# A change to a kernel

A Trainium2 kernel in Tile for eight cores. Each change is traced through the code before it is run; then its result is given, and at the end why.

## The inputs

From the reference program:

~~~python
D_MODEL = 2048
BATCH = 1
SEQ = 256
DEPTH = 1
CTX_LEN = 256
GRID_W = 64
RW_HEAD = 64
RW_WIDTH = D_MODEL // 2
RW_HEADS = RW_WIDTH // RW_HEAD
DECAY_LORA = 64
AAA_LORA = 64
CONV_W = 3
GN_EPS = 64e-5
MLA_HEADS = 8
QK_NOPE = 128
QK_ROPE = 64
QK_DIM = QK_NOPE + QK_ROPE
V_HEAD = 128
MLA_WIDTH = MLA_HEADS * V_HEAD
Q_LORA = 512
KV_LORA = 256
ROPE_BASE = 10000.0
Q_BLOCK = 128
EPS = 1e-6
IN_WIDTHS = (3 * RW_WIDTH,
             RW_WIDTH,
             2 * DECAY_LORA,
             2 * AAA_LORA,
             Q_LORA,
             KV_LORA,
             QK_ROPE,
             MLA_WIDTH,
             2 * D_MODEL)
IN_WIDTH = sum(IN_WIDTHS)
kernel_name = "hybrid_rwkv7_mla_prefix_dit_block"
f32 = jnp.float32
_drawn_inputs = setup_float32
def setup_float32(seed: int = 0) -> dict:
    key = jax.random.key(0)
    ks = iter(jax.random.split(key, 32))
    nrm = lambda shape, s: jax.random.normal(next(ks), shape, f32) * s
    D = D_MODEL
    conv_centre = jnp.array([0.0, 1.0, 0.0], f32)[None, :, None]
    return {
        "x": nrm((BATCH, SEQ, D), 1.0),
        "c": nrm((BATCH, D), 1.0),
        "ctx": nrm((BATCH, CTX_LEN, D), 1.0),
        "c_ctx": nrm((D,), 1.0),
        "norm_w": 1.0 + nrm((DEPTH, D), 0.05),
        "w_mod": nrm((DEPTH, D, 3 * D), 0.5 * D ** -0.5),
        "b_mod": nrm((DEPTH, 3 * D), 0.01),
        "w_in": nrm((DEPTH, D, IN_WIDTH), D ** -0.5),
        "conv_rkv": conv_centre + nrm((DEPTH, CONV_W, 3 * RW_WIDTH), 0.2),
        "w0": jax.random.uniform(next(ks), (DEPTH, 2, RW_WIDTH), f32, -4.0, 1.0),
        "w_decay_up": nrm((DEPTH, 2, DECAY_LORA, RW_WIDTH), 0.1 * DECAY_LORA ** -0.5),
        "a0": nrm((DEPTH, 2, RW_WIDTH), 0.5),
        "w_a_up": nrm((DEPTH, 2, AAA_LORA, RW_WIDTH), 0.5 * AAA_LORA ** -0.5),
        "k_k": 0.85 + nrm((DEPTH, RW_WIDTH), 0.05),
        "k_a": 1.0 + nrm((DEPTH, RW_WIDTH), 0.05),
        "r_k": nrm((DEPTH, RW_HEADS, RW_HEAD), 0.1),
        "ln_x_w": 1.0 + nrm((DEPTH, RW_WIDTH), 0.05),
        "ln_x_b": nrm((DEPTH, RW_WIDTH), 0.01),
        "q_norm_w": 1.0 + nrm((DEPTH, Q_LORA), 0.05),
        "w_uq": nrm((DEPTH, Q_LORA, MLA_HEADS * QK_DIM), Q_LORA ** -0.5),
        "kv_norm_w": 1.0 + nrm((DEPTH, KV_LORA), 0.05),
        "w_ukv": nrm((DEPTH, KV_LORA, MLA_HEADS * (QK_NOPE + V_HEAD)), KV_LORA ** -0.5),
        "q_gain": 1.0 + nrm((DEPTH, QK_DIM), 0.05),
        "k_gain": 1.0 + nrm((DEPTH, QK_DIM), 0.05),
        "w_branch_rwkv": nrm((DEPTH, RW_WIDTH, D), RW_WIDTH ** -0.5),
        "w_branch_mla": nrm((DEPTH, MLA_WIDTH, D), MLA_WIDTH ** -0.5),
        "w_out": nrm((DEPTH, D, D), D ** -0.5),
    }
def setup_float32(seed=0):
    import zlib
    import numpy as np
    out = dict(_drawn_inputs(seed))
    spreads = {}
    factors = {'c_ctx': 2.721,
     'norm_w': 3.056,
     'b_mod': 6.903,
     'w_decay_up': 64.0,
     'k_k': 200.0,
     'k_a': 5.99,
     'ln_x_w': 189.801,
     'ln_x_b': 200.0,
     'q_norm_w': 33.243,
     'w_uq': 6.361,
     'kv_norm_w': 34.882,
     'q_gain': 34.015,
     'k_gain': 34.458}
    for name, (base, spread) in spreads.items():
        noise = np.random.default_rng([zlib.crc32(name.encode()), seed]).standard_normal(out[name].shape)
        drawn = base * np.exp(spread * noise) if base else spread * noise
        out[name] = __import__('jax').numpy.asarray(drawn.astype(out[name].dtype))
    for name, factor in factors.items():
        out[name] = (out[name] * factor).astype(out[name].dtype)
    return out
def setup_inputs():
    return {k: jnp.asarray(v).astype(jnp.bfloat16) for k, v in setup_float32(0).items()}
~~~

## The kernel

This version passes the check below. Parts that the changes do not touch are left out, as marked.

~~~python
import numpy as np
import ml_dtypes
import concourse.bass as bass
import concourse.tile as tile
from concourse import mybir
ALL = ("core_a", "core_b", "hbm")
DUMP = None
def input_shard_spec():
    return {
        "w0": (None, None, ALL),
        "w_decay_up": (None, None, None, ALL),
        "a0": (None, None, ALL),
# ... lines 13 to 37 left out
    bf = np.concatenate([c.astype(np.float32) for c in cols], 1).astype(ml_dtypes.bfloat16)
# ... lines 39 to 55 left out
def kernel(tc, ins, outs):
    nc = tc.nc
    bf = mybir.dt.bfloat16
# ... lines 59 to 61 left out
    OP = mybir.AluOpType
    V, A, G, T = nc.vector, nc.scalar, nc.gpsimd, nc.tensor
# ... lines 64 to 91 left out
    def after(inst, other, sync=True):
        tc.add_manual_dep(
            inst.ins, other.ins.name,
            mybir.DependencyInfo(
                mybir.DependencyClass.Sync if sync else mybir.DependencyClass.NoSync, mybir.DependencyReason.DATA
            ),
            reason="order",
        )
    cpool = tc.tile_pool(name="const", bufs=1)
    wpool = tc.tile_pool(name="wts", bufs=1)
    mpool = tc.tile_pool(name="main", bufs=1)
    pspool = tc.tile_pool(name="ps", bufs=1, space=bass.MemoryType.PSUM)
    ET = mybir.EngineType
    manual = tc.manual_schedule(engines={ET.PE, ET.DVE, ET.Activation})
    with cpool as cp, wpool as wp, mpool as mp, pspool as pp, manual:
        def ps(shape, dt=f32, tag="rw"):
            return pp.tile(shape, dt, tag=tag, bufs={"rw": 2, "rd": 2, "pj": 2, "ml": 2}[tag], name=tag)
# ... lines 109 to 112 left out
        A.dma_start(out=rowsA[0:16, :], in_=ins["c"][0].rearrange("(r f) -> r f", f=128))
        A.dma_start(out=rowsA[16:32, :], in_=ins["c_ctx"][:].rearrange("(r f) -> r f", f=128))
        cb = cp.tile([128, cb_np.shape[1]], bf, name="cb")
        cbt = nc.inline_tensor(cb_np, name="cbt")
        A.dma_start(out=cb[:], in_=cbt[:, :])
        cf = cp.tile([128, 128], f32, name="cf")
        A.dma_start(out=cf[:], in_=nc.inline_tensor(cf_np, name="cft")[:, :])
        identf = cf[:]
        ident, LE, LT, GE, GT, HB = [cb[:, i * 128:(i + 1) * 128] for i in range(6)]
        Ipk, I64, B2 = cb[:, 768:800], cb[:, 800:864], cb[:, 864:866]
        ONES = cb[:, 866:867]
        HC, B264 = cb[:, 868:996], cb[:, 996:998]
        early = tc.tile_pool(name="early", bufs=1)
# ... lines 126 to 145 left out
        G.dma_start(out=rowsN[9:25, :], in_=ins["norm_w"][0].rearrange("(r f) -> r f", f=128))
# ... lines 147 to 149 left out
        ones = cp.tile([128, 128], bf, name="ones")
# ... lines 151 to 154 left out
        G.dma_start(out=rows8[2:6, :], in_=ins["q_norm_w"][0].rearrange("(r f) -> r f", f=128))
        G.dma_start(out=rows8[6:8, :], in_=ins["kv_norm_w"][0].rearrange("(r f) -> r f", f=128))
        G.dma_start(out=oneh[:], in_=cbt[0:8, bass.ds(pid, 1)])
        w0row = mp.tile([128, 2, 128], bf, name="w0row")
        wdu = wp.tile([128, 2, 128], bf, name="wdu")
        wau = wp.tile([128, 2, 128], bf, name="wau")
        epsg = cp.tile([128, 1], f32, name="epsg")
# ... lines 162 to 164 left out
        G.memset(wau[:], 0.0)
        DTb = cp.tile([128, 2, 8, 128], bf, name="DTb")
        D = cp.tile([128, 2, 8, 32], bf, name="D")
# ... lines 168 to 170 left out
        SP.dma_start(out=rowsB[2:3, :], in_=ins["r_k"][0].rearrange("h n -> (h n)").unsqueeze(0))
# ... lines 172 to 175 left out
        def wload(name, n, off, step, gate=None, tag=None, parts=2, free=0):
            t = wp.tile([128, 16, n], bf, name=name, tag=tag or name)
            m = 16 // parts
            for hf in range(parts):
# ... lines 180 to 184 left out
                if gate is not None and hf >= free:
                    after(i, gate)
            return t
        pr = ps([128, 32], bf, "ml")
# ... lines 189 to 192 left out
        A.activation(thc[:], colA[:], AF.Tanh, scale=0.5)
# ... lines 194 to 202 left out
        for b in (0, 2, 3):
            A.activation(xsq[:], xs[:, b, :], AF.Square, accum_out=ss[:, b:b + 1])
        V.tensor_tensor_reduce(xsq2[:], xs[:, 1, :], xs[:, 1, :], 1.0, 0.0, OP.mult, OP.add, accum_out=ss[:, 1:2])
        nlast = {}
        def newton(st):
            v = ss[:, 2 * st:2 * st + 2]
            V.tensor_scalar(v, v, 1.0 / 2048, 1e-6, OP.mult, OP.add)
            nlast[st] = rsqrt(mp, rs[:, 2 * st:2 * st + 2], v, 2, f"rx{st}", eng=G if st else V)
        def rsbc(st):
            prb = ps([128, 256], f32, "ml")
            for b2 in range(2):
                T.matmul(
                    prb[:, b2 * 128:b2 * 128 + 128], rs[:, 2 * st + b2:2 * st + b2 + 1].to_broadcast([128, 128]),
# ... lines 216 to 221 left out
        def xtrans(b, gs=(0, 1)):
            for g in gs:
                pt = ps([128, 8, 128], bf, ("rw", "rd", "pj", "rw")[b])
# ... lines 225 to 228 left out
        def xevac(b, g, rsb):
            dst = xT[:, 8 * g:8 * g + 8, b * 128:b * 128 + 128]
            b2 = b % 2
            rb = rsb[:, b2 * 128:b2 * 128 + 128].unsqueeze(1).to_broadcast([128, 8, 128])
            if b2 and g:
                xr = ep.tile([128, 8, 128], bf, tag="xr", bufs=2, name="xr")
                A.copy(xr[:], pts[b, g][:])
                nlast['xe'] = G.tensor_tensor(dst, xr[:], rb, OP.mult)
                after(nlast['xe'], nlast[1], sync=False)
            else:
                V.tensor_tensor(dst, pts[b, g][:], rb, OP.mult)
        pmod = ps([128, 4, 2], f32, "ml")
# ... lines 241 to 251 left out
        def warm(n):
            pwarm = ps([128, 512], f32, "ml")
            for _ in range(n):
# ... lines 255 to 268 left out
        prn = ps([128, 29], bf, "rd")
# ... lines 270 to 277 left out
        lastm = V.tensor_tensor(
            modv[:].rearrange("p (j c) -> p j c", c=2), pmod[:],
            colN[:, 25:29].unsqueeze(2).to_broadcast([128, 4, 2]), OP.add,
# ... lines 281 to 283 left out
        pr2 = ps([128, 7], bf, "ml")
        T.transpose(pr2[:], rowsB[:], cb[0:7, 0:7])
        psc = ps([128, 1], f32, "ml")
# ... lines 287 to 293 left out
        for j in range(9):
            A.activation(dconv[:, j, :], ident, AF.Copy, scale=colN[:, j:j + 1])
        w_lo = wload("w_lo", 128, 4096, 128, lastm, parts=4, free=2)
        w_k = wload("w_k", 128, 1024, 128, lastm)
        for d in range(2):
            after(SP.dma_start(out=wdu[64 * d:64 * d + 64, d, :], in_=ins["w_decay_up"][0, d]), lastm)
            after(SP.dma_start(out=wau[64 * d:64 * d + 64, d, :], in_=ins["w_a_up"][0, d]), lastm)
        hT = mp.tile([128, 16, 512], bf, name="hT", tag="hT")
        warm(10)
        xevac(2, 1, rsb1)
        kk_c, ka_c, rk_c, lnw_c, lnb_c = [colB[:, i:i + 1] for i in range(5)]
        mav = modA[:].rearrange("p r (j c) -> p r j c", c=2)
        g1 = mp.tile([128, 2, 16], f32, name="g1")
        sh = mp.tile([128, 2, 16], f32, name="sh")
        for c in range(2):
            V.scalar_tensor_tensor(
                g1[:, c, :].rearrange("p (r b) -> p r b", b=2), mav[:, :, 2:4, c], 1.0,
                colN[:, 9:25].rearrange("p (r b) -> p r b", b=2), OP.add, OP.mult,
            )
            V.tensor_copy(sh[:, c, :].rearrange("p (r b) -> p r b", b=2), mav[:, :, 0:2, c])
        def modulate(c, kts=range(16)):
            for kt in kts:
                h = hT[:, kt, 256 * c:256 * c + 256]
                hi = xT[:, kt, 256 * c:256 * c + 256]
                e = ("VAGVAGVAGVAGVAGV", "GVAGVAVGAVGAVGAV")[c][kt]
                if e == "A":
                    A.activation(h, hi, AF.Identity, bias=sh[:, c, kt:kt + 1], scale=g1[:, c, kt:kt + 1])
                else:
                    nlast["md" if e == "G" else "mv"] = (G if e == "G" else V).tensor_scalar(
                        h, hi, g1[:, c, kt:kt + 1], sh[:, c, kt:kt + 1], OP.mult, OP.add
                    )
        def proj(dst, w, c, kts=range(16)):
            cs = slice(256 * c, 256 * c + 256)
            for kt in kts:
                T.matmul(dst[:, cs], w[:, kt, :], hT[:, kt, cs], start=kt == 0, stop=kt == 15)
        lo = mp.tile([128, 512], bf, name="lo")
        loA = mp.tile([128, 8, 512], bf, name="loA", tag="loA")
        pl = ps([128, 512], f32, "rw")
# ... lines 332 to 366 stand in the diff
            T.matmul(plss[:, b:b + 1], losq[:, b * 128:b * 128 + 128], ONES, start=True, stop=True)
        lss = mp.tile([128, 4], f32, name="lss")
        lssA = mp.tile([128, 8, 4], f32, name="lssA")
        lastls = V.tensor_copy(lss[:], plss[:])
        broadcast(lssA[:], lss[:], "lss")
        w_v = wload("w_v", 128, 2048, 128, lastlo)
        cm = cp.tile([128, 5, 2, 32], mybir.dt.uint8, name="cm")
        after(SP.dma_start(
            out=cm[:].rearrange("p a b c -> p (a b c)"), in_=nc.inline_tensor(cm_np, name="cmt")[:, :]
        ), lastls)
        wuq = wp.tile([128, 4, 192], bf, name="wuq")
        wukv = wp.tile([128, 2, 256], bf, name="wukv")
        after(SP.dma_start(out=wuq[:], in_=ins["w_uq"][0].rearrange("(kt p) n -> p kt n", p=128)), lastls)
        after(SP.dma_start(out=wukv[:], in_=ins["w_ukv"][0].rearrange("(kt p) n -> p kt n", p=128)), lastls)
        w_r = wload("w_r", 128, 0, 128, lastls)
        w_kr = wload("w_kr", 64, 5120, 0, lastls)
        gains = mp.tile([128, 2, 192], bf, name="gains")
        after(SP.dma_start(out=gains[:, 0, :], in_=ins["q_gain"][0].partition_broadcast(128)), lastls)
        after(SP.dma_start(out=gains[:, 1, :], in_=ins["k_gain"][0].partition_broadcast(128)), lastls)
        rope = cp.tile([128, 2, 2, 64], f32, name="rope")
        after(SP.dma_start(
            out=rope[:].rearrange("p a b c -> p (a b c)"), in_=nc.inline_tensor(rope_np, name="ropet")[:, :]
        ), lastls)
        w_zr = wload("w_zr", 128, 3072, 128, lastls)
        gb = mp.tile([128, 256], bf, name="gb")
        after(SP.dma_start(out=gb[:], in_=bm[bass.ds(pid * 256 + 4096, 256)].partition_broadcast(128)), lastls)
        w_zm = wload("w_zm", 128, 5184, 128, lastls, tag="w_v")
        w_gm = wload("w_gm", 256, 8256, 256, lastls)
        w_gr = wload("w_gr", 256, 6208, 256, lastls)
        wbm = wp.tile([128, 8, 256], bf, name="wbm", tag="w_lo")
        after(SP.dma_start(out=wbm[:], in_=ins["w_branch_mla"][0].rearrange("(kt p) n -> p kt n", p=128)), lastls)
        wbr = wp.tile([128, 8, 256], bf, name="wbr", tag="w_k")
        after(SP.dma_start(out=wbr[:], in_=ins["w_branch_rwkv"][0].rearrange("(kt p) n -> p kt n", p=128)), lastls)
        wo = wp.tile([128, 16, 256], bf, name="wo")
        after(SP.dma_start(out=wo[:], in_=ins["w_out"][0].rearrange("(kt p) n -> p kt n", p=128)), lastls)
        wg = wp.tile([128, 16, 256], bf, name="wg")
        after(SP.dma_start(out=wg[:], in_=w_mod[:, :, bass.ds(pid * 256 + 4096, 256)]), lastls)
        xres = mp.tile([128, 2, 256], bf, name="xres")
        after(SP.dma_start(
            out=xres[:], in_=ins["x"][0].rearrange("(b p) n -> p b n", p=128)[:, :, bass.ds(pid * 256, 256)]
        ), lastls)
        a0h = mp.tile([128, 2], f32, name="a0h")
        G.tensor_scalar(a0h[:], colB[:, 5:7], 0.5, None, OP.mult)
# ... lines 410 to 417 left out
        kT = lp.tile([128, 512], bf, name="kT", tag="kT")
        kx = lp.tile([128, 512], bf, name="kx", tag="kx")
        ksq = lp.tile([128, 512], bf, name="ksq", tag="ksq")
        kkn = lp.tile([128, 512], bf, name="kkn")
        twd = lp.tile([128, 512], bf, name="twd", tag="twd")
        lw = lp.tile([128, 4, 2, 128], bf, name="lw", tag="lw")
        kss = mp.tile([128, 8], f32, name="kss")
        krs = mp.tile([128, 8], f32, name="krs")
        krb = mp.tile([128, 8, 64], bf, name="krb")
        cst = -0.5 * float(np.exp(-0.5))
        puv = ps([128, 512], f32, "pj")
        pws = []
        def warm2(n):
            pwarm = ps([128, 512], f32, "pj")
            for _ in range(n):
                T.matmul(pwarm[:], ident, hT[:, 0, :], start=True, stop=True)
        def mk_pw(hb):
            pw = ps([128, 2, 256], f32, "ml" if hb else "rw")
            for b2 in range(2):
                b = 2 * hb + b2
                T.matmul(
                    pw[:, b2, :], twd[:, b * 128:b * 128 + 128], wdu[:].rearrange("p a c -> p (a c)"),
                    start=True, stop=False,
                )
                T.matmul(pw[:, b2, :], ones[:], w0row[:].rearrange("p a c -> p (a c)"), start=False, stop=True)
            thw = lp.tile([128, 512], f32, tag="thw", bufs=2, name="thw")
            A.activation(thw[:], pw[:].rearrange("p a c -> p (a c)"), AF.Tanh, scale=0.5)
            pws.append(thw)
        def mk_lw(hb):
            V.tensor_scalar(
# ... lines 448 to 478 stand in the diff
        bh = lp.tile([128, 2, 512], bf, name="bh")
        Kh = lp.tile([128, 2, 512], bf, name="Kh")
        rho = lp.tile([128, 2, 256], bf, name="rho")
        kms = lp.tile([128, 2, 256], bf, name="kms")
        PC = lp.tile([128, 4, 4, 2], bf, name="PC")
        vT = lp.tile([128, 512], bf, name="vT")
        rT = lp.tile([128, 256], bf, name="rT")
        keep = []
        allm = ((LT, LE, GT), (GT, GE, LT))
        def cum(d, i):
            pc = ps([128, 512], f32, ("rw", "rd", "ml")[i])
            for b in range(4):
                T.matmul(pc[:, b * 128:b * 128 + 128], lw[:, b, d, :], allm[d][i], start=True, stop=True)
            keep[d][0].append(pc)
        for d in range(2):
            E1 = lp.tile([128, 512], bf, tag="E1", bufs=2, name="E1")
            E2 = lp.tile([128, 256], bf, tag="E2", bufs=2, name="E2")
            E3 = lp.tile([128, 512], bf, tag="E3", bufs=2, name="E3")
            E4 = lp.tile([128, 512], bf, tag="E4", bufs=2, name="E4")
            bn = lp.tile([128, 512], bf, tag="bn", bufs=2, name="bn")
            km = lp.tile([128, 512], bf, tag="km", bufs=2, name="km")
            na = lp.tile([128, 512], bf, tag="na", bufs=2, name="na")
            fm = lp.tile([128, 512], bf, tag="fm", bufs=2, name="fm")
            V.tensor_scalar(na[:], thas[d][:], -0.5, -0.5, OP.mult, OP.add)
            keep.append(([], E2, E4, bn, km, fm, E3, E1, na))
        proj(puv, w_v, 0, range(0, 6))
        cum(0, 0)
        cum(0, 1)
        pkb = ps([128, 512], f32, "ml")
        for b in range(4):
            T.matmul(
                pkb[:, b * 128:b * 128 + 128], krb[:, 2 * b:2 * b + 2, :].rearrange("p a c -> p (a c)"), ident,
                start=True, stop=True,
            )
        V.tensor_tensor(kkn[:], kx[:], pkb[:], OP.mult)
# ... lines 514 to 523 stand in the diff
            A.activation(E3[:], pcs[1][:], AF.Exp, scale=-1.0)
            V.tensor_tensor(bn[:], na[:], kkn[:], OP.mult)
# ... lines 526 to 539 stand in the diff
            G.tensor_tensor(km[:], fm[:], kT[:], OP.mult)
            G.tensor_tensor(KK[:, d, :], km[:], E3[:], OP.mult)
        Rt = lp.tile([128, 2, 8, 128], bf, name="Rt", tag="Rt")
        bht = lp.tile([128, 8, 128], bf, name="bht", tag="thw", bufs=2)
        Kht = lp.tile([128, 8, 128], bf, name="Kht", tag="kap2")
        Vt = lp.tile([128, 4, 128], bf, name="Vt")
        NT = lp.tile([128, 2, 8, 128], bf, name="NT", tag="NT")
        AkT = lp.tile([128, 2, 8, 128], bf, name="AkT", tag="AkT")
        Bb = lp.tile([128, 2, 4, 128], bf, name="Bb", tag="lw")
        Bk = lp.tile([128, 2, 4, 128], bf, name="Bk", tag="thw", bufs=2)
        X = lp.tile([128, 2, 8, 32], bf, name="X")
        DT = lp.tile([128, 2, 8, 32], bf, name="DT")
        TR = lp.tile([128, 2, 8, 128], bf, name="TR")
        def tposes(src, tag="rw"):
            pt = ps([128, 8, 128], bf, tag)
            for b in range(4):
                for d in range(2):
                    T.transpose(pt[:, 2 * b + d, :], src[:, d, b * 128:b * 128 + 128], ident)
            return pt
        def amat(dst, lhs, rhs, h, half, mask, tag, pool=False):
            pm = ps([128, 2, 2, 128], f32, tag)
            for b2 in range(2):
                b = 2 * half + b2
                for d in range(2):
                    T.matmul(
                        pm[:, b2, d, :], lhs[64 * h:64 * h + 64, d, b * 128:b * 128 + 128],
                        rhs[64 * h:64 * h + 64, d, b * 128:b * 128 + 128], start=True, stop=True,
                    )
            dv = dst[:, h, 4 * half:4 * half + 4, :].rearrange("p (b d) c -> p b d c", d=2)
            mk = mask[:].unsqueeze(1).to_broadcast([128, 2, 2, 128])
            if pool:
                A.copy(dv, pm[:])
                pmask.append(G.tensor_tensor(dv, dv, mk, OP.mult))
            else:
                V.tensor_tensor(dv, pm[:], mk, OP.mult)
            return None
        def mlev(l):
            return cm[:, l].unsqueeze(1).to_broadcast([128, 4, 2, 32])
        def dview(h):
            return D[:, h].rearrange("p (b d) c -> p b d c", d=2)
        pxs = {}
        def st_px1(h, l):
            px = ps([128, 8, 32], f32, "rd")
            for s in range(8):
                T.matmul(px[:, s, :], NT[:, h, s, :], Ipk if l == 0 else D[:, h, s, :], start=True, stop=True)
            pxs[h] = px
        def st_dt(h):
            V.transpose(DT[:, h].rearrange("p s c -> p (s c)"), D[:, h].rearrange("p s c -> p (s c)"))
            for q in range(4):
                V.tensor_copy(
                    DTb[32 * q:32 * q + 32, h, :, 32 * q:32 * q + 32], DT[32 * q:32 * q + 32, h]
                )
        def st_pred(h, l):
            V.copy_predicated(dview(h), mlev(l), pxs[h][:].rearrange("p (b d) c -> p b d c", d=2))
        def st_px2(h):
            px = ps([128, 8, 32], f32, "rd")
            for s in range(8):
                T.matmul(px[:, s, :], DTb[:, h, s, :], X[:, h, s, :], start=True, stop=True)
            pxs[h] = px
        fills = []
        pur = ps([128, 512], f32, "pj")
        def f_r(part):
            return lambda: proj(pur, w_r, 0, range(4 * part, 4 * part + 4))
        def fill(n=1):
            for _ in range(n):
                if fills:
                    fills.pop(0)()
        def f_rt():
            ptk = tposes(kap)
            A.copy(Rt[:, :, :, 0:64], ptk[:].rearrange("p s (h c) -> p h s c", h=2))
        def f_vt():
            ptv = ps([128, 4, 128], bf, "rw")
            for b in range(4):
                T.transpose(ptv[:, b, :], vT[:, b * 128:b * 128 + 128], ident)
            A.copy(Vt[:], ptv[:])
        def f_ak(h, half):
            return lambda: amat(AkT, KK, kap, h, half, strict, "rw", True)
        def f_pak(h):
            def run():
                pak = ps([128, 8, 64], f32, "rw")
                for s in range(8):
                    T.matmul(
                        pak[:, s, :], AkT[:, h, s, :], Vt[:, s // 2, 64 * h:64 * h + 64], start=True, stop=True
                    )
                A.copy(Rt[:, h, :, 64:128], pak[:])
            return run
# ... lines 626 to 633 left out
        def f_q(b):
            def run():
                if b == 0:
                    st["q"] = ps([128, 2, 192], f32, "ml")
                for i in range(4):
                    T.matmul(
                        st["q"][:, b, :], loA[:, 2 + i, b * 128:b * 128 + 128], wuq[:, i, :],
                        start=i == 0, stop=i == 3,
                    )
                if b == 1:
                    A.copy(qraw[:], st["q"][:])
            return run
        def f_kv(b):
            def run():
                if b % 2 == 0:
                    st["kv"] = ps([128, 2, 256], f32, "ml")
                for i in range(2):
                    T.matmul(
                        st["kv"][:, b % 2, :], loA[:, 6 + i, b * 128:b * 128 + 128],
                        wukv[:, i, :], start=i == 0, stop=i == 1,
                    )
                if b % 2:
                    A.copy(kvraw[:, b - 1:b + 1, :], st["kv"][:])
            return run
        def f_kr(b):
            def run():
                if b == 0:
                    st["kr"] = ps([128, 4, 64], f32, "ml")
                for kt in range(16):
                    T.matmul(
                        st["kr"][:, b, :], hT[:, kt, b * 128:b * 128 + 128], w_kr[:, kt, :],
                        start=kt == 0, stop=kt == 15,
                    )
                if b == 3:
                    A.copy(krr[:], st["kr"][:])
            return run
        pmask = []
        def f_seq(*fs):
            def run():
                for f in fs:
                    f()
            return run
        def evac_u(pu, ub, S):
            A.copy(ub[:, :, 2:258], pu.rearrange("p (s t) -> p s t", s=S))
        def f_vconv():
            st["pv"] = conv(2, ub_v, 2, "pj")
        def f_vT():
            A.copy(vT[:], st["pv"])
        def f_rc():
            evac_u(pur[:, 0:256], ub_r, 1)
        def f_rconv():
# ... lines 685 to 709 stand in the diff
        def f_bh(d):
            def run():
                V.tensor_tensor(bh[:, d, :], keep[d][3][:], keep[d][2][:], OP.mult)
            return run
        def f_bht():
            ptb = tposes(bh, "rw")
            A.copy(bht[:], ptb[:])
# ... lines 717 to 729 stand in the diff
            st_px1(0, l)
            st_dt(0)
            st_x(0)
# ... lines 733 to 774 stand in the diff
                for s4 in range(4):
                    s = 4 * half + s4
# ... lines 777 to 786 stand in the diff
        for q in range(4):
            r = slice(32 * q, 32 * q + 32)
            for h in range(2):
                hh = slice(64 * h, 64 * h + 64)
                for s in range(8):
                    T.matmul(
                        pms[q][hh, s, :], TR[r, h, s, 0:64], bht[r, s, hh], start=True, stop=True,
                        tile_position=(32 * q, 64 * h),
                    )
            V.tensor_tensor(Mt[:, q], pms[q][:], Pd[q][:], OP.add)
        pbs = [ps([128, 8, 64], f32, ("rd", "rw")[q // 2]) for q in range(4)]
        for q in range(4):
            r = slice(32 * q, 32 * q + 32)
            for h in range(2):
                hh = slice(64 * h, 64 * h + 64)
                for s in range(8):
                    T.matmul(
                        pbs[q][hh, s, :], Kht[r, s, hh], Vt[r, s // 2, hh], start=True, stop=False,
                        tile_position=(32 * q, 64 * h),
                    )
                    T.matmul(
                        pbs[q][hh, s, :], bht[r, s, hh], TR[r, h, s, 64:128], start=False, stop=True,
                        tile_position=(32 * q, 64 * h),
                    )
            A.copy(Bh[:, q], pbs[q][:])
        QT = lp.tile([128, 4, 128], bf, name="QT", tag="twd")
        def f_b(dst, lhs, h):
            return lambda: amat(dst, lhs, rho, h, 0, incl, "pj")
        def f_qt():
            pq = ps([128, 4, 128], f32, "pj")
            for s in range(4):
                for h in range(2):
                    hh = slice(64 * h, 64 * h + 64)
# ... lines 820 to 824 left out
        py = []
        def f_intra(h):
            def run():
                py.append(ps([128, 256], f32, "rw"))
                hh = slice(64 * h, 64 * h + 64)
# ... lines 830 to 837 left out
        def f_z(w, name, part):
            def run():
                if part == 0:
                    zs[name] = ps([128, 512], f32, "pj")
                proj(zs[name], w, 0, range(4 * part, 4 * part + 4))
                if part == 3:
                    pz = zs[name][:, 0:256]
                    th = lp.tile([128, 256], bf, name=name + "_th")
                    A.activation(th[:], pz, AF.Tanh, scale=0.5)
# ... lines 847 to 851 left out
        Hc = lp.tile([128, 256], f32, name="Hc", tag="fm", bufs=2)
        Gc = lp.tile([128, 256], f32, name="Gc", tag="fm", bufs=2)
# ... lines 854 to 866 left out
        tmp = lp.tile([128, 2, 2, 64], f32, name="ropetmp", tag="E4", bufs=2)
        tm2 = lp.tile([128, 2, 2, 64], f32, name="ropetm2", tag="E4", bufs=2)
# ... lines 869 to 873 left out
        def f_sq():
            for b in range(2):
                A.activation(scr[:], qraw[:, b, :], AF.Square, accum_out=sq[:, b:b + 1])
            for b in range(4):
                A.activation(scr[:, 0:128], kvraw[:, b, 0:128], AF.Square, accum_out=sq[:, 2 + b:3 + b])
                A.activation(scr[:, 0:64], krr[:, b, :], AF.Square, accum_out=sq[:, 6 + b:7 + b])
# ... lines 880 to 891 left out
        def f_qn():
# ... lines 893 to 896 left out
            for b in range(4):
                A.activation(vt2[:, b, :], kvraw[:, b, 128:256], AF.Copy, scale=rq[:, 2 + b:3 + b])
# ... lines 899 to 918 left out
        def f_split(i):
            x4, src, n = ((qx, qn, 2), (kx4, kn, 4))[i]
            def run():
                if n == 4:
                    G.memset(kx4[:, :, 3, 64:128], 0.0)
                A.copy(x4[:, :, 0, :], src[:, :, 0:128])
                G.tensor_tensor(x4[:, :, 1, :], src[:, :, 0:128], x4[:, :, 0, :], OP.subtract)
                A.copy(x4[:, :, 2, 0:64], src[:, :, 128:192])
# ... lines 927 to 931 left out
        def f_tq():
            ptq = ps([128, 6, 128], bf, "ml")
# ... lines 934 to 936 left out
        def f_tk(hb):
            def run():
                ptk4 = ps([128, 2, 4, 128], bf, "ml")
# ... lines 940 to 942 left out
                (A.copy if hb else V.tensor_copy)(
# ... lines 944 to 946 left out
        scale = 192.0 ** -0.5
        att = {}
        def f_sc(b, part):
            prs = ((0, 0), (0, 1), (1, 0), (2, 2), (2, 3))
            def run():
                if part == 0:
                    att[b] = ps([128, 512], f32, "ml")
# ... lines 954 to 959 left out
                if part == 2:
                    mx = mp.tile([128, 1], f32, tag="mx", bufs=2, name="mx")
                    V.reduce_max(mx[:], att[b][:], axis=mybir.AxisListType.X)
                    V.tensor_scalar(mx[:], mx[:], -scale, None, OP.mult)
                    att["mx", b] = mx
            return run
        def f_sm(b):
            def run():
                P = lp.tile([128, 512], bf, tag="E3", bufs=2, name="P")
                sm = mp.tile([128, 1], f32, tag="sm", bufs=2, name="sm")
                A.activation(P[:], att[b][:], AF.Exp, bias=att["mx", b][:], scale=scale, accum_out=sm[:])
# ... lines 971 to 974 left out
        def f_pt(b):
            def run():
                ptp = ps([128, 4, 128], bf, "ml")
# ... lines 978 to 983 left out
        def f_om():
            pom = ps([128, 256], f32, "ml")
# ... lines 986 to 991 left out
        def f_g(j, part):
            w = w_gr if j < 2 else w_gm
            def run():
# ... lines 995 to 1001 left out
                if part == 3:
                    A.activation(gates[:, j, :], pgs[j][:], AF.Tanh, scale=0.5)
# ... lines 1004 to 1006 left out
        def f_gx():
            pgm = ps([128, 256], f32, "pj")
            for kt in range(16):
                T.matmul(
                    pgm[:], sc[:, kt, 0:1].to_broadcast([128, 128]), wg[:, kt, :], start=kt == 0, stop=kt == 15
# ... lines 1012 to 1018 left out
        def f_bp(dst, lhs, h):
            return lambda: amat(dst, lhs, rho, h, 0, incl, "pj", True)
        def f_sqa(*idx):
            def run():
                for i in idx:
                    if i < 2:
                        A.activation(scr[:], qraw[:, i, :], AF.Square, accum_out=sq[:, i:i + 1])
                    elif i < 6:
                        A.activation(scr[:, 0:128], kvraw[:, i - 2, 0:128], AF.Square, accum_out=sq[:, i:i + 1])
                    else:
                        A.activation(scr[:, 0:64], krr[:, i - 6, :], AF.Square, accum_out=sq[:, i:i + 1])
            return run
        def f_zz(w, name, part):
            def run():
                if part == 0:
                    zs[name] = ps([128, 512], f32, "pj")
                proj(zs[name], w, 0, range(2 * part, 2 * part + 2))
                if part == 7:
                    pz = zs[name][:, 0:256]
                    th = lp.tile([128, 256], bf, name=name + "_th")
                    A.activation(th[:], pz, AF.Tanh, scale=0.5)
# ... lines 1040 to 1044 left out
        def f_gg(j, part):
            w = w_gr if j < 2 else w_gm
            def run():
# ... lines 1048 to 1054 left out
                if part == 7:
                    A.activation(gates[:, j, :], pgs[j][:], AF.Tanh, scale=0.5)
                    V.tensor_scalar(gates[:, j, :], gates[:, j, :], 0.5, 0.5, OP.mult, OP.add)
            return run
        fill(99)
        fills += [f_seq(f_b(Bb, bet, 0), f_lsum), f_seq(f_kr(0), f_sqa(0)), f_seq(f_b(Bb, bet, 1), f_sqa(1)), f_kr(1),
                  f_seq(f_bp(Bk, KK, 0), f_sqa(2)), f_kr(2), f_seq(f_bp(Bk, KK, 1), f_sqa(3)), f_kr(3), f_qt, f_sqa(4, 5),
                  f_intra(0), f_seq(f_intra(1), f_sqa(6, 7)), f_sqa(8, 9), f_rq]
        fills += [f_zz(w_zr, "zr", i) for i in range(8)] + [f_rk, f_hc, f_qn]
        fills += [f_zz(w_zm, "zm", i) for i in range(2)] + [f_kn, f_rope(0), f_rope(1)]
        fills += [f_zz(w_zm, "zm", i) for i in range(2, 8)] + [f_split(0), f_split(1)]
        fills += [f_gg(2, i) for i in range(8)] + [f_tq, f_tk(0), f_tk(1)]
        fills += [f_sc(0, 0), f_sc(0, 1), f_sc(0, 2), f_sm(0), f_sc(1, 0), f_sc(1, 1), f_sc(1, 2), f_sm(1)]
        fills += [f_gg(3, i) for i in range(8)] + [f_pt(0), f_pt(1), f_om]
        fills += [f_gg(j, i) for j in (0, 1) for i in range(8)]
# ... lines 1070 to 1086 left out
        for k in range(1, 15):
            for h in range(2):
                hh = slice(64 * h, 64 * h + 64)
                pz = ps([128, 2, 64], f32, "rd")
                for d in range(2):
                    b, q = orders[d][k]
                    T.matmul(pz[hh, d, :], I64[hh, :], Bh[hh, q, 2 * b + d, :], start=d == 0, stop=False)
# ... lines 1094 to 1096 left out
                (V.tensor_copy if h == 0 else A.copy)(Z[hh, k + 1], pz[hh])
                if k >= 8:
                    inter(k, h)
                fill()
        inter(15, 0)
        inter(15, 1)
        fill(99)
        yb = lp.tile([128, 256], bf, name="yb")
        V.tensor_copy(yb[0:64, :], py[0][0:64, :])
        A.copy(yb[64:128, :], py[1][64:128, :])
        dump(yb[:], "y")
        pyc = ps([128, 256], f32, "rw")
        T.matmul(pyc[:], HC, yb[:], start=True, stop=True)
        ysq = lp.tile([128, 256], bf, name="ysq")
        A.activation(ysq[:], pyc[:], AF.Square)
        yc = lp.tile([128, 256], f32, name="yc", tag="E1", bufs=2)
        V.tensor_tensor(yc[:], pyc[:], Gc[:], OP.mult)
        pvr = ps([128, 4], f32, "rd")
# ... lines 1115 to 1117 left out
        A.activation(sd[:], pvr[:], AF.Sqrt, bias=epsg[:])
        V.reciprocal(sd[:], sd[:])
        rnb = mp.tile([128, 4, 64], bf, name="rnb")
        V.tensor_copy(rnb[:], sd[:].unsqueeze(2).to_broadcast([128, 4, 64]))
        pnb = ps([128, 256], f32, "rd")
# ... lines 1123 to 1133 left out
        fill(99)
        mm = lp.tile([128, 2, 256], f32, name="mm", tag="bet")
# ... lines 1136 to 1141 left out
        for b in range(2):
            ts = slice(128 * b, 128 * b + 128)
            mg = lp.tile([128, 2, 128], bf, name="mg", tag="kT" if b else "ksq")
            for j in range(2):
# ... lines 1146 to 1148 left out
                t = lp.tile([128, 128], f32, tag="bn", bufs=2, name="mr")
# ... lines 1150 to 1153 left out
            mgs.append(mgA)
        f_gx()
        for b in range(2):
            ts = slice(128 * b, 128 * b + 128)
            mgA = mgs[b]
            pf = ps([128, 256], f32, "rw")
# ... lines 1160 to 1164 left out
            t = lp.tile([128, 256], f32, tag="fm", bufs=2, name="mf")
# ... lines 1166 to 1168 left out
            finA = mp.tile([128, 8, 256], bf, name=f"finA{b}", tag="loA" if b else "orA")
# ... lines 1170 to 1174 left out
~~~

## The check

Each version is built for the chip and then run in the instruction-level simulator with its race detector on. The run must end, and the outputs must be finite and agree with the reference within bounds. A version can fail by a data race, a semaphore race, a deadlock, NaN or inf, wrong values, a read of memory that it has not written, or a refusal by the build. The simulator fills memory that was never written with NaN and refuses most reads of bytes that still belong to an earlier tile. Tile gives a tile its slot at its first write; tiles of one tag take their slots in the order in which the code first writes them, while other ready work may be reordered; a deadlock over slots is found when the kernel is built.

## Change 1, to the kernel above

~~~diff
--- before.py
+++ after.py
@@ -332,35 +332,35 @@
         puk = ps([128, 512], f32, "rd")
         modulate(0)
         xevac(3, 0, rsb1)
-        modulate(1, range(8))
         proj(pl, w_lo, 0)
         V.tensor_scalar(lo[:, 0:256], pl[:, 0:256], scol[:], None, OP.mult)
         broadcast(loA[:, :, 0:256], lo[:, 0:256], "lorx")
-        modulate(1, range(8, 16))
+        modulate(1)
         proj(puk, w_k, 0)
         proj(pl, w_lo, 1)
-        after(G.memset(DTb[:], 0.0), nlast['md'], sync=False)
-        for d in range(2):
-            after(G.tensor_copy(D[:, d], Ipk.unsqueeze(1).to_broadcast([128, 8, 32])), nlast['md'], sync=False)
-        strict = cp.tile([128, 2, 128], bf, name="strict")
-        incl = cp.tile([128, 2, 128], bf, name="incl")
-        after(G.tensor_copy(strict[:, 0, :], LT), nlast['md'], sync=False)
-        after(G.tensor_copy(strict[:, 1, :], GT), nlast['md'], sync=False)
-        after(G.tensor_copy(incl[:, 0, :], LE), nlast['md'], sync=False)
-        after(G.tensor_copy(incl[:, 1, :], GE), nlast['md'], sync=False)
         early.__exit__(None, None, None)
         late = tc.tile_pool(name="late", bufs=1, reuse_waits="tile")
         lp = late.__enter__()
         lastlo = V.tensor_scalar(lo[:, 256:512], pl[:, 256:512], scol[:], None, OP.mult)
         broadcast(loA[:, :, 256:512], lo[:, 256:512], "lorc")
-        losq = lp.tile([128, 512], bf, name="losq")
-        A.activation(losq[:], pl[:], AF.Square)
         ub_k = mp.tile([128, 2, 260], bf, name="k_u")
         ub_v = mp.tile([128, 2, 260], bf, name="v_u")
         ub_r = mp.tile([128, 1, 260], bf, name="r_u")
         for ub in (ub_k, ub_v, ub_r):
             G.memset(ub[:, :, 0:2], 0.0)
             G.memset(ub[:, :, 258:260], 0.0)
+        after(G.memset(DTb[:], 0.0), lastlo)
+        for d in range(2):
+            after(G.tensor_copy(D[:, d], Ipk.unsqueeze(1).to_broadcast([128, 8, 32])), lastlo)
+        strict = cp.tile([128, 2, 128], bf, name="strict")
+        incl = cp.tile([128, 2, 128], bf, name="incl")
+        after(G.tensor_copy(strict[:, 0, :], LT), lastlo)
+        after(G.tensor_copy(strict[:, 1, :], GT), lastlo)
+        after(G.tensor_copy(incl[:, 0, :], LE), lastlo)
+        after(G.tensor_copy(incl[:, 1, :], GE), lastlo)
+        losq = lp.tile([128, 512], bf, name="losq")
+        A.copy(ub_k[:, 0, 2:258], puk[:, 0:256])
+        A.activation(losq[:], pl[:], AF.Square)
         proj(puk, w_k, 1)
         plss = ps([128, 4], f32, "ml")
         for b in range(4):
@@ -448,31 +448,32 @@
                 lw[:, 2 * hb:2 * hb + 2].rearrange("p a b c -> p (a b c)"), pws[hb][:], cst, cst, OP.mult, OP.add
             )
         A.activation(twd[:, 0:256], loA[:, 0, 0:256], AF.Tanh)
-        A.copy(ub_k[:, 0, 2:258], puk[:, 0:256])
+        A.copy(ub_k[:, 1, 2:258], puk[:, 256:512])
         mk_pw(0)
-        A.copy(ub_k[:, 1, 2:258], puk[:, 256:512])
-        warm2(5)
+        thas = [lp.tile([128, 512], bf, tag="tha", bufs=2, name="tha") for _ in range(2)]
+        def mk_tha(c):
+            cs = slice(256 * c, 256 * c + 256)
+            pa = ps([128, 2, 256], f32, "rd")
+            for d in range(2):
+                T.matmul(pa[:, d, :], wau[:, d, :], loA[:, 1, cs], start=True, stop=True)
+            for d in range(2):
+                A.activation(thas[d][:, cs], pa[:, d, :], AF.Tanh, scale=0.5, bias=a0h[:, d:d + 1])
         pkf = conv(1, ub_k, 2, "rw")
+        mk_tha(0)
         A.activation(ksq[:], pkf, AF.Square, scale=kk_c)
         mk_lw(0)
         V.tensor_scalar(kx[:], pkf, kk_c, None, OP.mult)
         A.activation(twd[:, 256:512], loA[:, 0, 256:512], AF.Tanh)
-        warm2(4)
+        warm2(2)
         pss = ps([128, 8], f32, "ml")
         for b in range(4):
             T.matmul(pss[:, 2 * b:2 * b + 2], ksq[:, b * 128:b * 128 + 128], B2, start=True, stop=True)
         mk_pw(1)
         V.tensor_scalar(kss[:], pss[:], 1e-12, None, OP.add)
         rsqrt(mp, krs[:], kss[:], 8, "rk")
+        mk_tha(1)
         mk_lw(1)
         V.tensor_copy(krb[:], krs[:].unsqueeze(2).to_broadcast([128, 8, 64]))
-        thas = []
-        for d in range(2):
-            pa = ps([128, 512], f32, "rd")
-            T.matmul(pa[:], wau[:, d, :], loA[:, 1, :], start=True, stop=True)
-            tha = lp.tile([128, 512], bf, tag="tha", bufs=2, name="tha")
-            A.activation(tha[:], pa[:], AF.Tanh, scale=0.5, bias=a0h[:, d:d + 1])
-            thas.append(tha)
         kap = lp.tile([128, 2, 512], bf, name="kap", tag="kap")
         bet = lp.tile([128, 2, 512], bf, name="bet", tag="bet")
         KK = lp.tile([128, 2, 512], bf, name="KK", tag="KK")
@@ -514,10 +515,9 @@
         V.tensor_copy(kT[:], pkf)
         cum(1, 0)
         cum(1, 1)
-        proj(puv, w_v, 0, range(6, 14))
         cum(0, 2)
         cum(1, 2)
-        proj(puv, w_v, 0, range(14, 16))
+        proj(puv, w_v, 0, range(6, 16))
         for d in range(2):
             pcs, E2, E4, bn, km, fm, E3, E1, na = keep[d]
             A.activation(E1[:], pcs[0][:], AF.Exp)
@@ -526,14 +526,14 @@
             V.tensor_tensor(kap[:, d, :], kkn[:], E1[:], OP.mult)
             V.tensor_tensor(bet[:, d, :], bn[:], E3[:], OP.mult)
         for d in range(2):
+            A.activation(keep[d][2][:], keep[d][0][2][:], AF.Exp)
+        for d in range(2):
             pcs, E2 = keep[d][:2]
             A.activation(
                 PC[:, :, :, d].rearrange("p q b -> p b q"),
                 pcs[1][:].rearrange("p (b q t) -> p b q t", b=4, t=32)[:, :, :, 31 if d == 0 else 0], AF.Exp,
             )
             A.activation(E2[:], pcs[1][:, 0:256], AF.Exp)
-        for d in range(2):
-            A.activation(keep[d][2][:], keep[d][0][2][:], AF.Exp)
         for d in range(2):
             pcs, E2, E4, bn, km, fm, E3 = keep[d][:7]
             G.tensor_scalar(fm[:], thas[d][:], kah[:, 0:1], kah[:, 1:2], OP.mult, OP.add)
@@ -685,25 +685,21 @@
             st["pr"] = conv(0, ub_r, 1, "pj")
         def f_rT():
             A.copy(rT[:], st["pr"])
+        Pd = [
+            lp.tile([128, 8, 64], bf, tag="tha" if q < 2 else "na", bufs=2, name="Pd") for q in range(4)
+        ]
+        def mk_pd(E, q):
+            return E.tensor_tensor(
+                Pd[q][:], I64.unsqueeze(1).to_broadcast([128, 8, 64]),
+                PC[:, q].rearrange("p b d -> p (b d)").unsqueeze(2).to_broadcast([128, 8, 64]), OP.mult,
+            )
+        mk_pd(G, 3)
+        lastpd = mk_pd(G, 2)
         st_tp = {}
         def f_tp(name, src, tag):
             def run():
                 st_tp[name] = tposes(src, tag)
             return run
-        for h in range(2):
-            amat(NT, bet, kap, h, 0, strict, "ml" if h else "rw")
-            amat(NT, bet, kap, h, 1, strict, "ml" if h else "rw")
-            if h == 0:
-                proj(puv, w_v, 1, range(0, 8))
-            if h == 1:
-                proj(puv, w_v, 1, range(8, 16))
-                evac_u(puv[:], ub_v, 2)
-                st_px1(0, 0)
-        st_pred(0, 0)
-        st_px1(1, 0)
-        f_vconv()
-        f_vT()
-        st_pred(1, 0)
         def f_rt():
             ptk = tposes(kap)
             A.copy(Rt[:, :, :, 0:64], ptk[:].rearrange("p s (h c) -> p h s c", h=2))
@@ -717,13 +713,26 @@
         def f_kht():
             ptK = tposes(Kh, "rw")
             V.tensor_copy(Kht[:], ptK[:])
+        mk_pd(V, 0)
+        for h in range(2):
+            amat(NT, bet, kap, h, 0, strict, "ml" if h else "rw")
+            amat(NT, bet, kap, h, 1, strict, "ml" if h else "rw")
         f_rt()
+        proj(puv, w_v, 1, range(0, 8))
+        st_px1(0, 0)
+        proj(puv, w_v, 1, range(8, 14))
+        st_pred(0, 0)
+        st_px1(1, 0)
+        proj(puv, w_v, 1, range(14, 16))
+        evac_u(puv[:], ub_v, 2)
+        st_pred(1, 0)
         fills += [
-            f_r(0), f_vt, f_r(1), f_seq(f_r(2), f_bh(0)),
-            f_r(3), f_ak(0, 0), f_seq(f_rc, f_ak(0, 1), f_bh(1)), f_q(0),
-            f_ak(1, 0), f_ak(1, 1), f_rconv, f_seq(f_rT, f_q(1), f_bht),
-            f_kv(0), f_pak(0), f_kv(1), f_pak(1), f_kv(2), f_kv(3),
+            f_seq(f_ak(0, 0), f_ak(0, 1)), f_seq(f_vconv, f_bh(0)),
+            f_seq(f_vT, f_ak(1, 0), f_ak(1, 1)), f_seq(f_r(0), f_bh(1)),
+            f_seq(f_r(1), f_vt), f_seq(f_r(2), f_pak(0)),
+            f_seq(f_r(3), f_bht), f_seq(f_rc, f_pak(1), f_q(0)),
         ]
+        fills += [f_rconv, f_seq(f_rT, f_q(1)), f_kv(0), f_kv(1), f_kv(2), f_kv(3)]
         def st_x(h):
             A.copy(X[:, h], pxs[h][:])
         for l in range(1, 5):
@@ -733,42 +742,30 @@
             fill()
             if l > 1:
                 st_pred(1, l - 1)
+            st_px2(0)
             st_px1(1, l)
             st_dt(1)
             st_x(1)
             fill()
-            st_px2(0)
             st_pred(0, l)
-            fill()
             st_px2(1)
-            if l == 4:
-                st_pred(1, 4)
-            fill()
+        st_pred(1, 4)
         for d in range(2):
             km, E4 = keep[d][4], keep[d][2]
             after(G.tensor_tensor(Kh[:, d, :], km[:], E4[:], OP.mult), pmask[3], sync=False)
+        st_dt(0)
+        fill()
+        st_dt(1)
+        fill()
         for d in range(2):
             G.tensor_tensor(rho[:, d, :], rT[:], keep[d][1][:], OP.mult)
-        Pd = [
-            lp.tile([128, 8, 64], bf, tag="tha" if q < 2 else "na", bufs=2, name="Pd") for q in range(4)
-        ]
-        def mk_pd(E, q):
-            return E.tensor_tensor(
-                Pd[q][:], I64.unsqueeze(1).to_broadcast([128, 8, 64]),
-                PC[:, q].rearrange("p b d -> p (b d)").unsqueeze(2).to_broadcast([128, 8, 64]), OP.mult,
-            )
         rkt = lp.tile([128, 256], bf, name="rkt")
         prod = lp.tile([128, 256], bf, name="prod")
-        lastpd = mk_pd(G, 3)
         for d in range(2):
             after(G.tensor_copy(kms[:, d, :], keep[d][4][:, 0:256]), lastpd, sync=False)
         G.tensor_tensor(kms[:, 0, :], kms[:, 0, :], kms[:, 1, :], OP.add)
         G.tensor_scalar(rkt[:], rT[:], rk_c, None, OP.mult)
         G.tensor_tensor(prod[:], rkt[:], kms[:, 0, :], OP.mult)
-        st_dt(0)
-        fill()
-        st_dt(1)
-        fill()
         for h in range(2):
             for half in range(2):
                 ptr = ps([128, 4, 128], f32, "rw")
@@ -777,10 +774,8 @@
                     T.matmul(ptr[:, s4, :], DTb[:, h, s, :], Rt[:, h, s, :], start=True, stop=True)
                 (V.tensor_copy if half == 0 else A.copy)(TR[:, h, 4 * half:4 * half + 4, :], ptr[:])
             if h == 0:
-                mk_pd(V, 0)
                 f_kht()
                 mk_pd(V, 1)
-        mk_pd(V, 2)
         Mt = lp.tile([128, 4, 8, 64], bf, name="Mt", tag="NT")
         Bh = lp.tile([128, 4, 8, 64], bf, name="Bh", tag="AkT")
         pms = [ps([128, 8, 64], f32, ("rd", "rw")[q // 2]) for q in range(4)]
~~~

### Trace

1. Hunks in order.
 - Hunk 1: `modulate(1)` is one call after the "lorx" broadcast; DTb, D, `strict` and `incl` setup moves after `lastlo`; the first `ub_k` copy moves ahead of `proj(puk, w_k, 1)`. Touches hT, `puk` (PSUM "rd") and `pl` ("rw").
 - Hunk 2: the `pa` matmuls become `mk_tha(0/1)`, split by column half ("rd"); the warm matmuls shrink.
 - Hunk 3: `proj(puv, w_v, 0, …)` runs 6 to 15 after all cums.
 - Hunk 4: the E4 exps precede PC and E2.
 - Hunk 5: `Pd` (tags "tha", "na") moves up, and its tiles 3 and 2 are written on GpSimd.
 - Hunk 6: NT, `f_rt`, the `puv` second half and level 0 are reordered; fills are regrouped.
 - Hunk 7: the level loop is reordered ("rd" slots); `st_dt`, the fills and `rho` move.
 - Hunk 8: the old `mk_pd` calls go.

2. Hunk 1, PE against the others. PE order is pl(0), puk(0), pl(1), puk(1). pl(0) needs hT columns 0:256, from `modulate(0)`. pl(1) needs `modulate(1)`, whose V, A and G parts read xT and wait on nothing from puk. ScalarE then runs `A.copy(ub_k[:, 0, 2:258], puk[:, 0:256])`, needing only puk(0), then losq, needing pl(1). puk(1) waits for that copy because they share a bank, and the copy is issued earlier on ScalarE. There is no circle.

3. Does the `start` of puk(1) spoil half 0? The Trainium skill's PSUM page says `first_mm` clears written-bits over the bank, not data. Half 0 is finished and already copied, and columns 256:512 start with their bits clear. The sums hold. `pl` has the same shape, with `lo[:, 0:256]` read before its second half.

4. Do the moved G operations meet a missing producer? `DTb` and `D` are first used by `st_dt` and `st_pred`, `strict` by the NT amats; all come later in the code. `after(…, lastlo)` makes G wait on a V instruction that needs pl(1), which needs only earlier modulate work. `strict` and `incl` live in `cp`, not in the closed early pool, and every `modulate` call still precedes `early.__exit__`. `ub_k` memsets cover 0:2 and 258:260, while the copies cover 2:258.

5. Hunk 2: are `thas` fully written, and does "rd" have room? At `mk_tha(0)` the earlier "rd" tile is `puk`, whose last read, `A.copy(ub_k[:, 1, 2:258], puk[:, 256:512])`, already stands earlier on ScalarE. Each `pa` is [128, 2, 256] fp32, 2048 bytes, one bank. The two matmuls each start and stop in disjoint columns, so the bit clear by the second harms no open sum. c=0 writes `thas[d][:, 0:256]`, c=1 writes 256:512, and the first full read is `V.tensor_scalar(na[:], thas[d][:], …)` after both. `a0h` and `wau` are written earlier. The conv of `ub_k` follows both copies.

6. Hunks 3 and 4: "ml" order is pss, pw(1), pkb, cum(0,2), cum(1,2). cum(0,2) needs a slot whose readers, `kss` and the second `thw`, precede. cum(1,2) may need the slot of pkb, released by `V.tensor_tensor(kkn[:], kx[:], pkb[:], …)`, earlier on V and fed by PE work that is already issued. `puv` keeps its own bank with `start` at kt=0 only, so the pause between trips 5 and 6 is harmless. The E4 exps read `pcs[2]`, complete by then, and freeing "ml" earlier only helps the h=1 NT amats.

7. Hunk 5: slots of `Pd`. `mk_pd(G, 3)` then `mk_pd(G, 2)` are the first writes on tag "na" after na[0] and na[1]. Those end at the bn products, earlier on V. `mk_pd(V, 0)` takes the slot of thas[0], whose last readers are na on V and `G.tensor_scalar(fm[:], thas[d][:], …)`. V thus waits for G, but that G instruction needs only thas and `kah`. Could G stand behind something that needs this V instruction? None of the G work waiting on later V output feeds fm. The km and KK work before Pd needs bet-side E3 and kT, produced earlier. `mk_pd(V, 1)` takes thas[1] later. PC is written by ScalarE before. G operands are all SBUF, so no PSUM rule is met.

8. Hunk 6, level 0. "rd" held cum(0,1) and cum(1,1), read by exps already on ScalarE. px1(0,0) and px1(1,0) take both slots; `st_pred(0, 0)` and `st_pred(1, 0)` free them. "rw" goes cum(0,0), cum(1,0), two NT amats for h=0, then `ptk`; each has an evacuation issued before the next reuse. "pj": puv, conv v, pur, conv r. puv is freed by `evac_u(puv[:], ub_v, 2)` after kt 15, conv v by `f_vT`.

9. Fills. The list has 8 + 6 = 14 entries. The loop pops 2 per level over 4 levels, making 8, and the two around `st_dt` make 10.
 - 1: AkT head 0. 2: vconv, bh0. 3: vT, AkT head 1. 4: r(0), bh1. 5: r(1), Vt. 6: r(2), pak0. 7: r(3), bht. 8: rc, pak1, q(0). 9: rconv. 10: rT, q(1).
 - pak0 reads Vt from 5; bht reads bh from 2 and 4; rc follows r(3). All in order.
 - `pmask[3]` exists after fill 3, before the Kh lines.
 - `rho` reads rT. With 8 pops in the loop, rT would be missing there; but the new position after the two extra fills puts pop 10 first. Closed by the placement of `G.tensor_tensor(rho[:, d, :], rT[:], …)`.
 - The four f_kv entries remain for `fill(99)`, before `f_sqa` is queued. Direct readers of `kvraw` in left-out lines between cannot be checked.

10. Hunk 7, loop by hand.
 - l=1: px1(0,1) takes a slot freed by pred(0,0); st_x(0) reads it. px2(0) takes a free slot (both earlier readers are issued). px1(1,1) takes the other. st_x(1) frees it, `st_pred(0, 1)` frees px2(0), and px2(1) lands.
 - l=2: px1(0,2) takes a slot while px2(1) is still live; V runs st_dt(0), needing only D[0], and then st_pred(1,1), which frees px2(1). px2(0) and px1(1,2) follow. The slot wait for px2(0) is met by st_x(0) or st_pred(1,1), both issued before it.
 - l=4: the same, and `st_pred(1, 4)` after the loop consumes the last px2(1).

11. Does `pxs` point at the right tile? st_pred(0,l) follows px2(0), and px1(1,l) changes only `pxs[1]`. st_pred(1,l-1) is called before px1(1,l) overwrites `pxs[1]`, and px1(1,l) then reads the updated D[1]. st_dt(0) at level l follows st_pred(0,l-1). px2(1) at level 4 reads DTb[1] before the final `st_dt(1)` rewrites it; tile tracking orders that across engines.

12. Hunk 8 and the tail. `Mt` (tag "NT") is written after the last px1. All four Pd are written before Mt's `Pd[q]` reads: 3, 2, 0, then 1 in the h==0 block. TR needs Rt 0:64 from `f_rt` and 64:128 from fills 6 and 8. bht precedes Bk on tag "thw" as needed, since the Bk fills are queued only later.

13. Weighing. No fault is found in slot order, data order or bank use. The riskiest new access is the moved rT read by `rho`, closed by the two fills just ahead that reach entry 10; next is V waiting on G for the slot of Pd[0]. The broadcast body and line 733's neighbourhood are partly unseen. The forecast is a pass.

Verdict before the run: it passes the check (chance of passing: 84 in 100).

### Result

The version passed the check.

## Why change 1 passed

A near version read memory that it had not written, or went out of bounds:

~~~text
concourse.bass_interp.WorkerFailure: Worker process crashed during simulation: 1 (exit code 1), 2 (exit code 1), 3 (exit code 1), 4 (exit code 1), 5 (exit code 1), 6 (exit code 1), 7 (exit code 1), 8 (exit code 1)
Worker 1 raised RuntimeError: Attempt to read data for sbuf tensor rT_717 (id: 103) accessed memory that's potentially conflicting with
- xs_126 (line 128, id: 10)
(The other workers' errors are in this exception's `raised`, and on stderr.)
~~~

From that version to this one:

~~~diff
--- before.py
+++ after.py
@@ -754,4 +754,8 @@
             km, E4 = keep[d][4], keep[d][2]
             after(G.tensor_tensor(Kh[:, d, :], km[:], E4[:], OP.mult), pmask[3], sync=False)
+        st_dt(0)
+        fill()
+        st_dt(1)
+        fill()
         for d in range(2):
             G.tensor_tensor(rho[:, d, :], rT[:], keep[d][1][:], OP.mult)
@@ -763,8 +767,4 @@
         G.tensor_scalar(rkt[:], rT[:], rk_c, None, OP.mult)
         G.tensor_tensor(prod[:], rkt[:], kms[:, 0, :], OP.mult)
-        st_dt(0)
-        fill()
-        st_dt(1)
-        fill()
         for h in range(2):
             for half in range(2):
~~~

The weakest place is `G.tensor_tensor(rho[:, d, :], rT[:], ...)`. `rT` has one writer, `A.copy(rT[:], st["pr"])` in `f_rT`, and it is issued only when its entry in `fills` is popped.

The new list holds 8 + 6 = 14 entries, with `f_seq(f_rT, f_q(1))` tenth. The level loop now calls `fill()` twice in each of 4 levels, so 8 entries are gone when it ends. `f_rconv` is ninth. The two `fill()` calls after `st_dt(0)` and `st_dt(1)` pop entries 9 and 10, and both stand before `rho` and `rkt`. So `rT` is written before its first reader.

In the near version those calls came after `prod`. The reads of `rT` were then issued with no write before them. The message names `rT_717` as read while its bytes may still belong to `xs_126`, an earlier tile. The first failing read is likely the d=0 `rho` product; the message names the tile, not the instruction.

The rule comes from the code and the stated check: Tile derives its dependences from the order in which accesses are traced and gives a slot at first write, so a read traced before its write has no producer to wait for. Moving the pops ahead supplies it. Slot order in the "rd", "pj" and "tha" tags raises no fault in this run.

On a chip. No chip run of this version is shown, and a pass in the simulator leaves that open.

The trace in hindsight. Step 9 decided it: it counted eight pops in the loop, saw that `rT` would be missing there, and closed it by the two extra fills. The near run confirms that `rT` is missing there; the count itself comes from the printed loop.

Step 1 is false in "the old `mk_pd` calls go": `mk_pd(V, 0)` and `mk_pd(V, 2)` go, while `mk_pd(V, 1)` stays in the `h == 0` block, as step 12 uses it. Step 1 is also false in "`st_dt`, the fills and `rho` move", and step 13 in "the moved rT read": the `rho` lines are unchanged context in the diff, and the `st_dt` and `fill()` lines move ahead of them.

Step 13 is false in "line 733's neighbourhood are partly unseen": that hunk's first line is a printed `fill()`, and the three lines before it are printed, so the pop count rests on no unseen line.

The pass settles, for the simulator, the doubts on `broadcast` and on left-out readers of `kvraw`. Step 7's slot reasoning met no contradiction.

To carry over. When a change regroups deferred entries or removes pops from a loop, count the pops traced before each direct reader and check that the entry writing its tile, here `rT`, has already been popped.
